# A change to a kernel

A Trainium2 kernel in raw Bass. Each change is traced through the code before it is run; then its result is given, and at the end why.

## The inputs

From the reference program:

~~~python
D_MODEL = 1024
BATCH = 1
SEQ = 128
DEPTH = 1
DEC_BATCH = 1
DEC_SEQ = 256
PAST_LEN = 128
GRID_W = 64
D_A = 256
D_B = 256
D_C = 512
D_MIX = D_A + D_B + D_C
N_HEADS_C = 4
HEAD_K = D_C // N_HEADS_C
HEAD_V = D_C // N_HEADS_C
CONV_A = 3
CONV_B = 31
CHUNK = 32
N_EXPERTS = 16
N_GROUPS = 4
EXPERTS_PER_GROUP = N_EXPERTS // N_GROUPS
TOP_K = 2
GROUP_SCORE_K = 2
D_EXPERT = 512
N_MOD = 6
EPS = 1e-6
MASK_VALUE = -1e9
IN_WIDTHS = (D_A, D_A, D_A, D_B, D_B, D_C, D_C, D_C, D_C, D_C)
D_IN = sum(IN_WIDTHS)
kernel_name = 'hybrid_conv_hgrn2_moe_prefix_flow_step'
_drawn_inputs = setup_inputs
def setup_inputs(seed: int = 0) -> dict:
    key = jax.random.key(seed)
    ks = jax.random.split(key, 26)
    nrm = lambda k, shape, s: jax.random.normal(k, shape, jnp.float32) * s
    return {
        'x_prompt': nrm(ks[0], (BATCH, SEQ, D_MODEL), 1.0),
        'x_sample': nrm(ks[1], (DEC_BATCH, DEC_SEQ, D_MODEL), 1.0),
        'state_hgrn': nrm(ks[2], (DEC_BATCH, DEPTH, 2, N_HEADS_C, HEAD_K, HEAD_V), 0.5),
        'c': nrm(ks[3], (DEC_BATCH, D_MODEL), 1.0),
        'c_ctx': nrm(ks[4], (D_MODEL,), 1.0),
        'norm_mix_g': 1.0 + nrm(ks[5], (DEPTH, D_MODEL), 0.02),
        'norm_ffn_g': 1.0 + nrm(ks[6], (DEPTH, D_MODEL), 0.02),
        'final_norm_g': 1.0 + nrm(ks[7], (D_MODEL,), 0.02),
        'w_ada': nrm(ks[8], (DEPTH, D_MODEL, N_MOD * D_MODEL), 0.5 * D_MODEL ** -0.5),
        'b_ada': nrm(ks[9], (DEPTH, N_MOD * D_MODEL), 0.02),
        'w_in': nrm(ks[10], (DEPTH, D_MODEL, D_IN), D_MODEL ** -0.5),
        'w_out': nrm(ks[11], (DEPTH, D_MIX, D_MODEL), D_MIX ** -0.5),
        'conv_a_w': nrm(ks[12], (DEPTH, CONV_A, D_A), CONV_A ** -0.5),
        'conv_b_w': nrm(ks[13], (DEPTH, CONV_B, D_B), CONV_B ** -0.5),
        'conv_b_b': nrm(ks[14], (DEPTH, D_B), 0.02),
        'ln_b_g': 1.0 + nrm(ks[15], (DEPTH, D_B), 0.02),
        'ln_b_b': nrm(ks[16], (DEPTH, D_B), 0.02),
        'lb_logits': nrm(ks[17], (2, DEPTH, D_C), 0.5),
        'gnorm_c_g': 1.0 + nrm(ks[18], (DEPTH, D_C), 0.02),
        'w_router': nrm(ks[19], (D_MODEL, N_EXPERTS), D_MODEL ** -0.5),
        'b_router': nrm(ks[20], (N_EXPERTS,), 0.01),
        'w_gate': nrm(ks[21], (DEPTH, N_EXPERTS, D_MODEL, D_EXPERT), D_MODEL ** -0.5),
        'w_up': nrm(ks[22], (DEPTH, N_EXPERTS, D_MODEL, D_EXPERT), D_MODEL ** -0.5),
        'w_down': nrm(ks[23], (DEPTH, N_EXPERTS, D_EXPERT, D_MODEL), D_EXPERT ** -0.5),
    }
def setup_inputs(seed=0):
    import zlib
    import numpy as np
    out = dict(_drawn_inputs(seed))
    spreads = {}
    factors = {'state_hgrn': 36.969,
     'norm_mix_g': 2.692,
     'norm_ffn_g': 3.11,
     'final_norm_g': 8.132,
     'conv_b_b': 3.428,
     'ln_b_g': 8.0,
     'ln_b_b': 5.768,
     'gnorm_c_g': 5.876}
    for name, (base, spread) in spreads.items():
        noise = np.random.default_rng([zlib.crc32(name.encode()), seed]).standard_normal(out[name].shape)
        drawn = base * np.exp(spread * noise) if base else spread * noise
        out[name] = __import__('jax').numpy.asarray(drawn.astype(out[name].dtype))
    for name, factor in factors.items():
        out[name] = (out[name] * factor).astype(out[name].dtype)
    return out
~~~

## The kernel

This version passes the check below. Parts that the changes do not touch are left out, as marked.

~~~python
from contextlib import ExitStack
import concourse.bass as bass
from concourse import mybir
F32 = mybir.dt.float32
F32R = mybir.dt.float32r
I32 = mybir.dt.int32
U8 = mybir.dt.uint8
ALU = mybir.AluOpType
ACT = mybir.ActivationFunctionType
AX = mybir.AxisListType.X
P = 128
D = 1024
J = D // P
CTX, LAT, GRID_W = 128, 256, 64
TOK = CTX + LAT
NT = TOK // P
# ... lines 17 to 22 left out
EXPERTS, GROUPS, PER_GROUP = 16, 4, 4
# ... lines 24 to 85 left out
def build(nc, x_prompt, x_sample, state_hgrn, c, c_ctx, norm_mix_g, norm_ffn_g, final_norm_g, w_ada, b_ada,
# ... lines 87 to 89 left out
    with ctx:
        def sb(name, shape, dt=F32):
            return ctx.enter_context(nc.sbuf_tensor(name, shape, dt))
        def sem(name):
            return ctx.enter_context(nc.semaphore(name))
# ... lines 95 to 97 left out
        lhs_hi = sb("lhs_hi", [P, 8 * TOK], F32R)
        lhs_lo = sb("lhs_lo", [P, 8 * TOK], F32R)
# ... lines 100 to 106 left out
        iota_row = sb("iota_row", [P, P])
# ... lines 108 to 124 left out
        sel_e = sb("sel_e", [P, EXPERTS])
        brt = sb("brt", [P, EXPERTS])
        gidx = sb("gidx", [P, GROUPS])
        eidx = sb("eidx", [P, EXPERTS])
# ... lines 129 to 147 left out
        place_t = sb("place_t", [P, NT, P], F32R)
# ... lines 149 to 173 left out
        ub = cut(area2, 6 * HW + 4 * TOK, 2, TOK)
        assert 6 * HW + 6 * TOK <= SECOND
        kt = cut(area2, 0, 4, HEADS, P)
        hn = cut(area2, 0, HEADS, TOK)
        hr = hn[0:HEADS, 0, :]
        og = cut(area2, HW, HEADS, TOK)
        s0 = cut(area2, 3 * HW, 2, HEADS * P)
        st_out_f = area2[:, 3 * HW + 1024:3 * HW + 1536]
        sf2 = cut(area2, 2 * HW, HEADS, P)
        sb1 = cut(area2, 2 * HW + 512, HEADS, P)
        st_out_b = area2[:, 2 * HW + 1024:2 * HW + 1536]
        xnt = cut(area2, 0, J, TOK)
        xn = cut(area1, 0, NT, D)
        junk = area1[:, NT * D:NT * D + D]
        int_a = area1[:, 5 * D:5 * D + P].bitcast(I32)
        int_b = area1[:, 5 * D + P:5 * D + 2 * P].bitcast(I32)
        int_c = area1[:, 5 * D + 2 * P:5 * D + 3 * P].bitcast(I32)
        cw = area1[:, 6 * D:6 * D + 256]
        gw = area1[:, 6 * D + 256:6 * D + 384]
        row_g1 = cut(rows, 0, 2, D)
        row_sh2 = cut(rows, 2 * D, 2, D)
        row_sc2 = cut(rows, 4 * D, 2, D)
        row_g2 = cut(area3, D, 2, D)
        row_g = area3[:, 3 * D:4 * D]
        h2 = cut(area4, 0, NT, D)
        h2t = cut(area4, NT * D, J, TOK)
        acc = cut(area4, NT * D, NT, D)
        sgate = area4[:, 0:FE]
        eact = area4[:, FE:2 * FE]
        y3 = cut(area4, 0, NT, D)
        rt = area4[:, 2 * NT * D:2 * NT * D + 11 * NT * EXPERTS]\
            .rearrange("p (k t e) -> p k t e", t=NT, e=EXPERTS)
        rpair = sb("rpair", [P, NT * GROUPS, 6])
        code = sb("code", [P, NT])
        codem = sb("codem", [P, NT, 4 * GROUPS])
        gates = sb("gates", [P, NT, EXPERTS + PER_GROUP])
        gsel4 = sb("gsel4", [P, NT, PER_GROUP])
        gate4 = sb("gate4", [P, PER_GROUP])
        bank = [ctx.enter_context(nc.psum_tensor(f"bank{i}", [P, 512], F32)) for i in range(8)]
        x_landed = [sem(f"x_landed{t}") for t in range(NT)]
        cond_landed, small_landed, rows_landed = sem("cond_landed"), sem("small_landed"), sem("rows_landed")
        w_landed = [sem(f"w_landed{i}") for i in range(NRAW)]
        state_landed, ffn_g_landed, final_g_landed = sem("state_landed"), sem("ffn_g_landed"), sem("final_g_landed")
# ... lines 217 to 223 stand in the diff
        std_ready, rstd_ready, xn_ready = sem("std_ready"), sem("rstd_ready"), sem("xn_ready")
        ssq_ready = sem("ssq_ready")
        par_ready, par_evac, lb_ready = sem("par_ready"), sem("par_evac"), sem("lb_ready")
        xt_ready, xt_evac = sem("xt_ready"), sem("xt_evac")
        h_ready, h_ready_pool, h_hi, h_lo = sem("h_ready"), sem("h_ready_pool"), sem("h_hi"), sem("h_lo")
        proj_act, proj_dve = sem("proj_act"), sem("proj_dve")
        gates_ready, tots_ready, prep_ready = sem("gates_ready"), sem("tots_ready"), sem("prep_ready")
        kc_ready, score_ready, s_merged = sem("kc_ready"), sem("score_ready"), sem("s_merged")
        q_step, k_step = sem("q_step"), sem("k_step")
        kt_ready, kt_evac, kv_ready, kv_out, state_ready = (sem("kt_ready"), sem("kt_evac"), sem("kv_ready"),
                                                            sem("kv_out"), sem("state_ready"))
        convb_step, conva_step = sem("convb_step"), sem("conva_step")
        ln_mean, ln_centred, ln_sq, ln_var, ln_std, ln_norm, ln_sig = (
            sem("ln_mean"), sem("ln_centred"), sem("ln_sq"), sem("ln_var"), sem("ln_std"), sem("ln_norm"),
            sem("ln_sig"))
        o_ready, o_sq, o_gated, o_sum = sem("o_ready"), sem("o_sq"), sem("o_gated"), sem("o_sum")
        o_std, o_rstd, o_spread, o_norm = sem("o_std"), sem("o_rstd"), sem("o_spread"), sem("o_norm")
        tile_done = sem("tile_done")
        y_hi, y_lo = sem("y_hi"), sem("y_lo")
        row_ready, row_act, row_dve = sem("row_ready"), sem("row_act"), sem("row_dve")
        x2_ready, h2_ready, h2t_ready, h2t_evac = sem("x2_ready"), sem("h2_ready"), sem("h2t_ready"), sem("h2t_evac")
        h2_hi, h2_lo = sem("h2_hi"), sem("h2_lo")
        logits_ready, shifted, exp_ready = sem("logits_ready"), sem("shifted"), sem("exp_ready")
        wr_zero, router_done, router_evac = sem("wr_zero"), sem("router_done"), sem("router_evac")
        group_ready, rank_ready, flag_ready = sem("group_ready"), sem("rank_ready"), sem("flag_ready")
        place_ready, gsel_ready, gather_ready, gather_evac = sem("place_ready"), sem("gsel_ready"), sem("gather_ready"), sem("gather_evac")
        spread_ready, hg_hi_ready, hg_lo_ready = sem("spread_ready"), sem("hg_hi_ready"), sem("hg_lo_ready")
        slot_gate, slot_gate_evac, turn_ready, turn_evac = (sem("slot_gate"), sem("slot_gate_evac"),
                                                            sem("turn_ready"), sem("turn_evac"))
        silu_ready, eact_ready, at_ready, at_hi_ready, at_lo_ready = (
            sem("silu_ready"), sem("eact_ready"), sem("at_ready"), sem("at_hi_ready"), sem("at_lo_ready"))
        ys_hi, ys_lo, comb_ready, comb_added = sem("ys_hi"), sem("ys_lo"), sem("comb_ready"), sem("comb_added")
        acc_zero, place_t_zero, x3_ready, y_ready = sem("acc_zero"), sem("place_t_zero"), sem("x3_ready"), sem("y_ready")
        ada_v = w_ada[0].rearrange("(p j) n -> p j n", j=J)
        win_v = w_in[0].rearrange("(p j) n -> p j n", j=J)
        x_tiles = [x_prompt[0], x_sample[0, 0:P, :], x_sample[0, P:2 * P, :]]
        y_tiles = [y_prompt[0], y_sample[0, 0:P, :], y_sample[0, P:2 * P, :]]
        def spread(vec, n):
            return bass.AP(vec.tensor, vec.offset, [[0, P], [1, n]])
        def front_source(x):
            if x[0] == "ada":
                _, a, half, i = x
                n0 = ADA[a][0] * D + half * 512
# ... lines 267 to 333 left out
        def block_total(one, tot, lev, half):
# ... lines 335 to 337 left out
            return v.rearrange("p h (n o) -> p h n o", o=1).broadcast_to([P, HEADS, n, 1 << lev])
# ... lines 339 to 342 left out
        def vec_place(dve, it):
            for t in range(NT):
                dve.tensor_scalar(place[:, t, :], iota_row[:], codem[:, t, bass.ds(it, 1)], None, ALU.is_equal)\
# ... lines 346 to 348 left out
        def pe_gather(pe, it, half, first=False):
# ... lines 350 to 353 left out
            for t in range(NT):
                x = slice(t * D + half * 512, t * D + (half + 1) * 512)
                pe.matmul(bank[6 + half][:], place[:, t, :], lhs_hi[:, x], start=(t == 0), stop=False)
                last = pe.matmul(bank[6 + half][:], place[:, t, :], lhs_lo[:, x], start=False, stop=(t == NT - 1))
            last.then_inc(gather_ready, 1)
        def act_gather(act, it, half):
            act.wait_ge(gather_ready, it * 2 + (half + 1))
            act.activation(hgf[:, half * 512:(half + 1) * 512], bank[6 + half][:], ACT.Copy)\
# ... lines 362 to 370 left out
        def act_spread(act, it, half):
            act.wait_ge(spread_ready, it * 2 + (half + 1))
            act.activation(hg_hi[:, 4 * half:4 * half + 4, :], bank[half][:].rearrange("p (j t) -> p j t", j=4),
                           ACT.Copy).then_inc(hg_hi_ready, 1)
        def vec_spread(dve, it, half):
            dve.wait_ge(hg_hi_ready, it * 2 + (half + 1))
            dve.tensor_tensor(hg_lo[:, 4 * half:4 * half + 4, :], bank[half][:].rearrange("p (j t) -> p j t", j=4),
                              hg_hi[:, 4 * half:4 * half + 4, :].bitcast(F32), ALU.subtract)\
# ... lines 379 to 390 left out
        def act_output(act, it):
            act.wait_ge(w_used, it * NG + NFS)
            for half in range(2):
                act.activation(ys_h[:, half * 512:(half + 1) * 512], bank[4 + half][:], ACT.Copy).then_inc(ys_hi, 1)
        def vec_output(dve, it, half):
            cols = slice(half * 512, (half + 1) * 512)
            dve.wait_ge(ys_hi, it * 2 + (half + 1))
            dve.tensor_tensor(ys_l[:, cols], bank[4 + half][:], ys_h[:, cols].bitcast(F32), ALU.subtract)\
                .then_inc(ys_lo, 1)
        def pe_combine(pe, it, t):
            if t == 0:
                pe.wait_ge(ys_lo, it * 2 + 2)
            for half in range(2):
                if t:
                    pe.wait_ge(comb_added, it * 6 + (2 * t + half - 1))
                cols = slice(half * 512, (half + 1) * 512)
                pe.matmul(bank[6 + half][:], place_t[:, t, :], ys_h[:, cols], start=True, stop=False)
                pe.matmul(bank[6 + half][:], place_t[:, t, :], ys_l[:, cols], start=False, stop=True)\
                    .then_inc(comb_ready, 1)
        def vec_combine(dve, it, t):
            for half in range(2):
                cols = slice(half * 512, (half + 1) * 512)
                dve.wait_ge(comb_ready, it * 6 + (2 * t + half + 1))
                dve.tensor_tensor(acc[:, t, cols], acc[:, t, cols], bank[6 + half][:], ALU.add)\
                    .then_inc(comb_added, 1)
        def act_group(act, it, g):
            def high(n):
                if n < NG:
                    act.wait_ge(w_landed[raw_slot(n)], it * (16 * NG // NRAW) + 16 * ((NFRONT + n) // NRAW + 1))
                    act.wait_ge(w_used, it * NG + (NFS + n - NSPLIT + 1))
                    act.activation(whi[:, split_slot(n), :], raw[:, raw_slot(n), :], ACT.Copy).then_inc(hi_ready, 1)
# ... lines 422 to 424 left out
            for n in range(NG):
                high(n + AHEAD)
                for e in range(PER_GROUP):
# ... lines 428 to 432 left out
                    if n == AT_AFTER[e] + 1:
                        act.wait_ge(at_ready, it * PER_GROUP + (e + 1))
                        act.activation(at_hi[:, e % 2], bank[3][:].rearrange("p (j s) -> p j s", j=4), ACT.Copy)\
                            .then_inc(at_hi_ready, 1)
                if n == TURN_AFTER + 1:
                    act.wait_ge(turn_ready, it + 1)
                    act.activation(place_t[:], bank[3][:, 0:TOK].rearrange("p (t s) -> p t s", t=NT), ACT.Copy)\
# ... lines 440 to 445 left out
        def pe_group(pe, it, g):
            for n in range(NG):
# ... lines 448 to 457 left out
                if what == "D":
                    for half in range(2):
                        w = slice(half * 512, (half + 1) * 512)
                        last = three(pe, bank[4 + half][:], at_hi[:, e % 2, i, :], at_lo[:, e % 2, i, :],
                                     whi[:, slot, w], wlo[:, slot, w], e == 0 and i == 0, e == 3 and i == 3)
                else:
# ... lines 464 to 466 left out
                    for jj in range(2):
                        j = 2 * i + jj
                        w = slice(jj * 512, (jj + 1) * 512)
# ... lines 470 to 496 left out
        def vec_group(dve, it, g):
            def low(n):
                if n < NG:
                    dve.wait_ge(hi_ready, it * NG + (NFS + n + 1))
                    dve.tensor_tensor(wlo[:, split_slot(n), :], raw[:, raw_slot(n), :],
                                      whi[:, split_slot(n), :].bitcast(F32), ALU.subtract).then_inc(lo_ready, 1)
            for n in range(AHEAD):
                low(n)
            for n in range(NG):
# ... lines 506 to 515 left out
                for e in range(PER_GROUP):
# ... lines 517 to 523 left out
                    if n == AT_AFTER[e] + 1:
                        dve.wait_ge(at_hi_ready, it * PER_GROUP + (e + 1))
                        dve.tensor_tensor(at_lo[:, e % 2], bank[3][:].rearrange("p (j s) -> p j s", j=4),
                                          at_hi[:, e % 2].bitcast(F32), ALU.subtract).then_inc(at_lo_ready, 1)
# ... lines 528 to 534 left out
        def modulate(eng, j, ready):
            eng.wait_ge(xt_evac, j + 1)
            for cond, cols in ((0, slice(0, CTX)), (1, slice(CTX, TOK))):
                eng.tensor_scalar(xnt[:, j, cols], xnt[:, j, cols], scl[:, j, cond:cond + 1],
                                  shf[:, j, cond:cond + 1], ALU.mult, ALU.add).then_inc(ready, 1)
# ... lines 540 to 552 left out
        def _(pool):
# ... lines 554 to 560 left out
            pool.affine_select(out=ident[:], in_=ident[:], compare_op=ALU.not_equal, fill=1.0, base=0,
                               pattern=[[-1, P]], channel_multiplier=1).then_inc(consts, 1)
            pool.memset(ones[:], 1.0).then_inc(consts, 1)
            pool.memset(eps[:], EPS).then_inc(consts, 1)
# ... lines 565 to 575 left out
            pool.wait_ge(consts, 1)
            chain(pool.tensor_tensor(sel_e[:], ident[:, 0:EXPERTS], ident[:, 32:32 + EXPERTS], ALU.add))
            for q in (2, 3):
                chain(pool.tensor_tensor(sel_e[:], sel_e[:], ident[:, 32 * q:32 * q + EXPERTS], ALU.add))
            chain(pool.iota(int_a, [[1, P]], base=0, channel_multiplier=0))
            chain(pool.iota(int_b, [[0, P]], base=0, channel_multiplier=1))
            pool.memset(upper[:], 1.0).then_inc(consts, 1)
            pool.memset(sel_h[:].rearrange("p a b -> p (a b)")[:, 0::HEADS + 1], 1.0).then_inc(consts, 1)
            pool.wait_ge(consts, 5)
            pool.affine_select(out=upper[:], in_=upper[:], compare_op=ALU.is_ge, fill=0.0, base=-1,
                               pattern=[[1, P]], channel_multiplier=-1).then_inc(consts, 1)
            for out, pattern, base in ((iota_row[:], [[1, P]], 0), (gidx[:], [[-1, GROUPS]], GROUPS),
                                       (eidx[:], [[-1, EXPERTS]], EXPERTS), (goff[:], [[TOK, GROUPS]], 0),
                                       (base_it[:], [[P, 4], [TOK, GROUPS]], 0)):
                pool.iota(out, pattern, base=base, channel_multiplier=0,
                          allow_small_or_imprecise_dtypes=True).then_inc(consts, 1)
# ... lines 592 to 596 left out
            for w in range(8):
# ... lines 598 to 601 left out
                pool.tensor_scalar(f, f, lbt[:, 3, w:w + 1], lbt[:, 2, w:w + 1], ALU.mult, ALU.add)\
# ... lines 603 to 625 left out
        def _(act):
# ... lines 627 to 634 left out
            act.dma_start(wr[:, :, 0:EXPERTS], w_router.rearrange("(p j) e -> p j e", j=J))\
                .then_inc(small_landed, 16)
            act.dma_start(brt[:], spread(b_router, EXPERTS)).then_inc(small_landed, 16)
# ... lines 638 to 643 left out
            act.wait_ge(consts, 3)
            act.activation(std[:, 0, :], ssq[:, 0, :], ACT.Sqrt, bias=eps[:], scale=1.0 / D).then_inc(std_ready, 1)
            act.wait_ge(par_ready, 3)
            act.activation(ct[:, 0, :], bank[4][:, 0:NROW], ACT.Copy).then_inc(par_evac, 1)
            act.activation(ct[:, 1, :], bank[4][:, 64:64 + NROW], ACT.Copy).then_inc(par_evac, 1)
            act.activation(gt[:], bank[4][:, 128:140], ACT.Copy).then_inc(par_evac, 1)
            act.wait_ge(lb_ready, 1)
            act.activation(lbt[:, 0, :], lbt[:, 0, :], ACT.Exp).then_inc(lb_ready, 1)
            def ada_evacuate(blk):
# ... lines 653 to 655 left out
                act.activation(part[:, slot, half * 512:(half + 1) * 512], bank[6 + blk % 2][:], ACT.Copy)\
# ... lines 657 to 663 left out
            for j in range(J):
                act.wait_ge(xt_ready, j + 1)
                act.activation(xnt[:, j, :], bank[j % 4][:, 0:TOK], ACT.Copy).then_inc(xt_evac, 1)
            ada_evacuate(2)
            ada_evacuate(3)
            def high(s, slot, landed, landed_at, free_at=None):
# ... lines 670 to 672 left out
                act.activation(whi[:, s, :], raw[:, slot, :], ACT.Copy).then_inc(hi_ready, 1)
# ... lines 674 to 680 left out
            for j in range(J):
# ... lines 682 to 687 left out
                act.activation(lhs_hi[:, j * TOK:(j + 1) * TOK], xnt[:, j, :], ACT.Copy).then_inc(h_hi, 1)
            def assemble_keys(lev):
# ... lines 690 to 703 left out
                act.activation(out, src, ACT.Copy).then_inc(kc_ready, 1)
# ... lines 705 to 712 left out
            for n in range(NWIN):
                high_front(n + 2)
                kind, h = WIN[n]
                if kind != "i":
                    act.wait_ge(w_used, n + 1)
                    ps = bank[n % 2][:, 0:TOK]
                    if kind in ("ff", "fb"):
                        d = kind == "fb"
                        act.activation((ff, fb)[d][:, h, :], ps, ACT.Sigmoid).then_inc(proj_act, 1)
                        act.activation(ak[:, int(d), h, :], ps, ACT.Sigmoid, scale=-1.0).then_inc(proj_act, 1)
# ... lines 723 to 728 left out
                    elif kind == "ac":
                        act.activation(ua[:, h, :], ps, ACT.Copy).then_inc(proj_act, 1)
                    elif kind == "ab":
                        act.activation(ab[:, h, :], ps, ACT.Copy).then_inc(proj_act, 1)
                elif h == 3:
                    act.wait_ge(w_used, n + 1)
                    for t in range(NT):
                        act.activation(v_tok[:, t, :], bank[2 + t][:], ACT.Copy).then_inc(proj_act, 1)
# ... lines 737 to 748 left out
            for k in range(4):
                act.activation(kt[:, k], bank[k][:].rearrange("p (h s) -> p h s", h=HEADS), ACT.Copy)\
                    .then_inc(kt_evac, 1)
            def y_high(k, m, src):
                act.activation(lhs_hi[:, m * TOK:(m + 1) * TOK], src, ACT.Copy).then_inc(y_hi, 1)
# ... lines 754 to 756 left out
            for d, out in ((0, st_out_f), (1, st_out_b)):
                act.wait_ge(kv_ready, d + 1)
                act.activation(out, bank[d][:], ACT.Copy).then_inc(kv_out, 1)
# ... lines 760 to 763 left out
            act.activation(ub[:, 0, :], bank[7][:, 0:TOK], ACT.Sqrt, bias=eps[:], scale=1.0 / 256).then_inc(ln_std, 1)
            for h in range(HEADS):
                act.wait_ge(o_ready, h + 1)
                act.activation(hn[:, h, :], bank[2 + h][:, 0:TOK], ACT.Square).then_inc(o_sq, 1)
            act.wait_ge(y_lo, 1)
            act.dma_start(row_g, spread(norm_ffn_g[0], D)).then_inc(ffn_g_landed, 16)
            act.wait_ge(o_sum, 1)
            act.activation(hr, bank[6][0:HEADS, 0:TOK], ACT.Sqrt, bias=eps[0:HEADS, :], scale=1.0 / P)\
                .then_inc(o_std, 1)
            for m in range(2):
                act.wait_ge(ln_norm, 5)
                act.activation(ub[:, m, :], yb[:, m, :], ACT.Sigmoid).then_inc(ln_sig, 1)
            for h in range(HEADS):
                act.wait_ge(o_norm, h + 1)
                y_high(2 + h, 4 + h, og[:, h, :])
            for m in range(2):
                act.wait_ge(ln_norm, 6 + m)
                y_high(6 + m, 2 + m, yb[:, m, :])
            def row_evacuate(r):
                v, cond, half = r // 4, r // 2 % 2, r % 2
                dst = {0: row_g1, 1: row_sh2, 3: row_g2}[v]
                act.wait_ge(row_ready, ROWS.index(r) + 1)
                src = bank[6 + r % 2] if r < 12 else bank[r - 12]
                act.activation(dst[:, cond, half * 512:(half + 1) * 512], src[:], ACT.Copy)\
                    .then_inc(row_act, 1)
            high_front(NWIN + 4)
            for r in range(0, 4):
                row_evacuate(r)
            for k in (5, 6, 7):
                high_front(NWIN + k)
            for r in range(4, 8):
                row_evacuate(r)
            act.wait_ge(row_dve, 4)
            act.dma_start(row_g, spread(final_norm_g, D)).then_inc(final_g_landed, 16)
            for t in range(NT):
                act.wait_ge(x2_ready, 2 * (2 * t + 2))
                act.activation(h2[:, t, :], xres[:, t, :], ACT.Square, accum_out=ssq[:, 1, t:t + 1])\
                    .then_inc(ssq_ready, 1)
                act.wait_ge(ssq_ready, NT + t + 1)
                act.activation(std[:, 1, t:t + 1], ssq[:, 1, t:t + 1], ACT.Sqrt, bias=eps[:], scale=1.0 / D)\
                    .then_inc(std_ready, 1)
            for t in range(NT):
                act.wait_ge(h2_ready, 2 * t + 2)
                for half in range(2):
                    act.wait_ge(h2t_ready, 2 * t + half + 1)
# ... lines 809 to 826 stand in the diff
                act_spread(act, 0, half)
            act.wait_ge(flag_ready, 1)
            done = passes(act)
            experts(act, act_group)
            act_output(act, done)
            for t in range(NT):
                act.wait_ge(x3_ready, X3_AHEAD + 2 * t + 1)
                act.activation(y3[:, t, :], xres[:, t, :], ACT.Square, accum_out=ssq[:, 2, t:t + 1])\
                    .then_inc(ssq_ready, 1)
                act.wait_ge(ssq_ready, 2 * NT + t + 1)
                act.activation(std[:, 2, t:t + 1], ssq[:, 2, t:t + 1], ACT.Sqrt, bias=eps[:], scale=1.0 / D)\
                    .then_inc(std_ready, 1)
        @block.tensor
        def _(pe):
            pe.wait_ge(csel_ready, 2)
            def ada_chunk(n, a, half, i):
                blk = 2 * a + half
                out = bank[6 + blk % 2]
                pe.wait_ge(w_landed[n % NRAW], 16 * (n // NRAW + 1))
                if i == 0 and blk >= 2:
                    pe.wait_ge(ada_evac, blk - 1)
                for jj in range(2):
                    j = 2 * i + jj
                    q = j % 4
                    last = pe.matmul(out[32 * q:32 * q + 32, :], csel[:, j, :],
                                     raw[:, n % NRAW, jj * 512:(jj + 1) * 512], start=(j < 4), stop=(j >= 4))
                last.then_inc(ada_used, 1)
            def modulation(a):
                pe.wait_ge(ada_evac, 2 * a + 2)
                if a == 0:
                    pe.wait_ge(par_evac, 3)
                for j in range(J):
                    last = pe.matmul(bank[5 - a][:, 2 * j:2 * j + 2], part[:, ADA[a][1], j::J],
                                     sel_t[:], start=True, stop=True)
                last.then_inc(mod_ready, 1)
            for n in range(8):
                ada_chunk(n, *FRONT[n][1:])
            pe.wait_ge(consts, 3)
            pe.wait_ge(const_step, NCHAIN)
            pe.wait_ge(rows_landed, 16 * 7)
            pe.transpose(bank[4][:, 0:NROW], cw[0:NROW, 0:P], ident[0:NROW, 0:NROW]).then_inc(par_ready, 1)
            pe.transpose(bank[4][:, 64:64 + NROW], cw[0:NROW, P:2 * P], ident[0:NROW, 0:NROW]).then_inc(par_ready, 1)
            pe.transpose(bank[4][:, 128:140], gw[0:12, :], ident[0:12, 0:12]).then_inc(par_ready, 1)
# ... lines 870 to 881 left out
            def scores(lev):
# ... lines 883 to 891 left out
                for t in range(NT):
                    if lev:
                        pe.wait_ge(s_merged, NT * (lev - 1) + t + 1)
                    for h in range(HEADS):
                        out = bank[2 + t][:, h * P:(h + 1) * P]
                        at = slice(t * P, (t + 1) * P)
# ... lines 898 to 908 left out
            def win_chunk(n):
# ... lines 910 to 913 left out
                if kind != "i":
# ... lines 915 to 922 left out
                    for j in range(J):
                        if n == 0:
                            pe.wait_ge(h_lo, j + 1)
                        w = slice(j * P, (j + 1) * P)
                        x = slice(j * TOK, (j + 1) * TOK)
                        last = three(pe, bank[n % 2][:, 0:TOK], whi[:, slot, w], wlo[:, slot, w],
                                     lhs_hi[:, x], lhs_lo[:, x], j == 0, j == J - 1)
                else:
                    for jj in range(2):
                        j = 2 * h + jj
                        w = slice(jj * 512, (jj + 1) * 512)
                        for t in range(NT):
                            x = slice(j * TOK + t * P, j * TOK + (t + 1) * P)
                            last = three(pe, bank[2 + t][:], lhs_hi[:, x], lhs_lo[:, x],
# ... lines 937 to 987 left out
            for h in range(HEADS):
                out = bank[2 + h]
                hs = slice(h * P, (h + 1) * P)
                if h < 2:
                    from_scores(h)
                for t in (1, 2):
                    at = slice(t * P, (t + 1) * P)
# ... lines 995 to 1020 left out
            def head_spread(h):
# ... lines 1022 to 1028 left out
                pe.matmul(bank[6 + h % 2][:, 0:TOK], ident[0:HEADS, h:h + 1].broadcast_to([HEADS, P]), hr,
                          start=True, stop=True).then_inc(o_spread, 1)
            def out_chunk(k, t):
                s, m = NWIN + k, WOUT[k]
                for half in range(2):
                    x = slice(m * TOK + t * P, m * TOK + (t + 1) * P)
                    w = slice(half * 512, (half + 1) * 512)
                    last = three(pe, bank[2 * t + half][:], lhs_hi[:, x], lhs_lo[:, x],
# ... lines 1037 to 1062 left out
            def turn_h2(t):
                pe.wait_ge(h2_ready, 2 * t + 2)
                for half in range(2):
                    for jj in range(4):
                        j = 4 * half + jj
                        last = pe.transpose(bank[2 * t + half][:, jj * P:(jj + 1) * P], h2[:, t, j::J], ident[:])
                    last.then_inc(h2t_ready, 1)
            def router(t):
# ... lines 1071 to 1074 left out
                at = slice(t * P, (t + 1) * P)
# ... lines 1076 to 1086 left out
            for t in range(NT):
                pe.wait_ge(router_evac, t + 1)
                last = pe.matmul(bank[7][:, t * EXPERTS:(t + 1) * EXPERTS], hgf[:, t * P:(t + 1) * P], sel_e[:],
# ... lines 1090 to 1095 left out
            pe.wait_ge(consts, 11)
# ... lines 1097 to 1105 left out
            pe.wait_ge(h2_lo, NT)
# ... lines 1107 to 1112 left out
            pe.wait_ge(place_t_zero, 1)
# ... lines 1114 to 1118 left out
        def _(dve):
            n_step = [0]
            def step(ins):
                n_step[0] += 1
                ins.then_inc(vec_step, 1)
                dve.wait_ge(vec_step, n_step[0])
            step(dve.memset(csel[:], 0.0))
# ... lines 1126 to 1130 left out
            step(dve.tensor_tensor(int_c, int_a, int_b, ALU.bitwise_xor))
# ... lines 1132 to 1140 left out
            dve.tensor_tensor(lbt[:, 0, :], gt[:, 4:12], gt[:, 4:12], ALU.subtract).then_inc(lb_ready, 1)
            dve.wait_ge(lb_ready, 2)
            step(dve.reciprocal(lbt[:, 1, :], lbt[:, 0, :]))
            dve.tensor_tensor(lbt[:, 1, :], lbt[:, 0, :], lbt[:, 1, :], ALU.mult).then_inc(lb_ready, 1)
            dve.wait_ge(lb_ready, 3)
            dve.tensor_tensor(lbt[:, 2, :], lbt[:, 1, :], lbt[:, 1, :], ALU.subtract).then_inc(lb_ready, 1)
            dve.wait_ge(lb_ready, 4)
            dve.tensor_scalar(lbt[:, 3, :], lbt[:, 2, :], -1.0, 1.0, ALU.mult, ALU.add).then_inc(lb_ready, 1)
            def per_cond(v):
                return v.rearrange("p (j o) -> p j o", o=1).broadcast_to([P, J, 2])
            dve.wait_ge(small_landed, 64)
            dve.wait_ge(mod_ready, 1)
            step(dve.tensor_tensor(scl[:], bank[5][:, 0:16].rearrange("p (j c) -> p j c", c=2),
                                   per_cond(bada[:, 1, :]), ALU.add))
            dve.scalar_tensor_tensor(out=scl[:], in0=scl[:], scalar=1.0, in1=per_cond(gmix[:]), op0=ALU.add,
                                     op1=ALU.mult).then_inc(mod_done, 1)
            def low(s, slot, at):
                dve.wait_ge(hi_ready, at)
                dve.tensor_tensor(wlo[:, s, :], raw[:, slot, :], whi[:, s, :].bitcast(F32), ALU.subtract)\
# ... lines 1160 to 1166 left out
            dve.tensor_tensor(shf[:], bank[4][:, 0:16].rearrange("p (j c) -> p j c", c=2),
                              per_cond(bada[:, 0, :]), ALU.add).then_inc(mod_done, 1)
            dve.wait_ge(mod_done, 2)
            def h_low(j):
                dve.wait_ge(h_hi, j + 1)
                x = slice(j * TOK, (j + 1) * TOK)
                dve.tensor_tensor(lhs_lo[:, x], xnt[:, j, :], lhs_hi[:, x].bitcast(F32), ALU.subtract)\
# ... lines 1174 to 1182 left out
            def merge(lev):
                for t in range(NT):
# ... lines 1185 to 1188 left out
                    else:
                        dve.wait_ge(s_merged, NT * (lev - 1) + t + 1)
                        mask = masks[:, lev - 1:lev, :].broadcast_to([P, HEADS, P])
# ... lines 1192 to 1204 left out
            def conv_b(first, last):
                for tap in range(first, last):
                    for m in range(2):
# ... lines 1208 to 1211 left out
                        if tap == 0:
                            dve.tensor_scalar(y, u, w_b(m, CONV_B // 2), extra(m, 0), ALU.mult, ALU.add)\
# ... lines 1214 to 1222 left out
                        dve.scalar_tensor_tensor(out=y[:, lo:hi], in0=u[:, lo + shift:hi + shift], scalar=w,
                                                 in1=y[:, lo:hi], op0=ALU.mult, op1=ALU.add)\
                            .then_inc(convb_step, 1)
            def conv_a():
                for m in range(2):
                    dve.tensor_scalar(ya[:, m, :], ua[:, m, :], w_a(m, 1), None, ALU.mult).then_inc(conva_step, 1)
                for d in (-1, 1):
                    for m in range(2):
# ... lines 1231 to 1235 left out
                        dve.scalar_tensor_tensor(out=rows_y[:, :, lo:hi], in0=rows_u[:, :, lo + d:hi + d],
                                                 scalar=w_a(m, 1 + d), in1=rows_y[:, :, lo:hi], op0=ALU.mult,
                                                 op1=ALU.add).then_inc(conva_step, 1)
                        lo, hi = max(0, -d), CTX - max(0, d)
                        dve.scalar_tensor_tensor(out=y[:, lo:hi], in0=u[:, lo + d:hi + d], scalar=w_a(m, 1 + d),
                                                 in1=y[:, lo:hi], op0=ALU.mult, op1=ALU.add)\
                            .then_inc(conva_step, 1)
            for n in range(NWIN):
# ... lines 1244 to 1250 left out
                if kind == "q":
# ... lines 1252 to 1255 left out
                    dve.tensor_tensor(ksum[:, h, :], ak[:, 0, h, :], ak[:, 1, h, :], ALU.add).then_inc(prep_ready, 1)
# ... lines 1257 to 1283 left out
            for m in range(2):
                dve.wait_ge(ln_mean, 1)
                dve.scalar_tensor_tensor(out=yb[:, m, :], in0=bank[6][:, 0:TOK], scalar=-1.0 / 256,
                                         in1=yb[:, m, :], op0=ALU.mult, op1=ALU.add).then_inc(ln_centred, 1)
# ... lines 1288 to 1291 left out
            def y_low(k, m, src):
                dve.wait_ge(y_hi, k + 1)
                x = slice(m * TOK, (m + 1) * TOK)
                dve.tensor_tensor(lhs_lo[:, x], src, lhs_hi[:, x].bitcast(F32), ALU.subtract).then_inc(y_lo, 1)
# ... lines 1296 to 1298 left out
            for d, (tot, t, old, new) in enumerate(((tot_f, 1, s0[:, 0, :], sf2), (tot_b, 2, s0[:, 1, :], sb1))):
                dve.wait_ge(kv_ready, 3 + d)
                for h in range(HEADS):
                    dve.scalar_tensor_tensor(out=new[:, h, :], in0=old[:, h * P:(h + 1) * P],
                                             scalar=totals(tot, LEVELS)[:, h, t:t + 1],
                                             in1=bank[2 + d][:, h * P:(h + 1) * P], op0=ALU.mult, op1=ALU.add)\
# ... lines 1305 to 1316 left out
            for m in range(2):
# ... lines 1318 to 1320 left out
                dve.tensor_scalar(yb[:, m, :], yb[:, m, :], extra(m, 1), extra(m, 2), ALU.mult, ALU.add)\
# ... lines 1322 to 1335 left out
                dve.wait_ge(ln_norm, 6 + m)
                y_low(6 + m, 2 + m, yb[:, m, :])
            low_front(NWIN + 4)
            low_front(NWIN + 5)
            dve.wait_ge(ffn_g_landed, 16)
            for r in range(8, 12):
                cond, half = r // 2 % 2, r % 2
                cols = slice(half * 512, (half + 1) * 512)
                dve.wait_ge(row_ready, ROWS.index(r) + 1)
                dve.scalar_tensor_tensor(out=row_sc2[:, cond, cols], in0=bank[6 + r % 2][:], scalar=1.0,
                                         in1=row_g[:, cols], op0=ALU.add, op1=ALU.mult).then_inc(row_dve, 1)
            low_front(NWIN + 6)
            low_front(NWIN + 7)
            def residual(t):
                if t < NT - 1:
                    dve.wait_ge(tile_done, t + 1)
                else:
                    dve.wait_ge(w_used, NFS)
                dve.wait_ge(row_act, 4)
                for half in range(2):
                    cols = slice(half * 512, (half + 1) * 512)
                    dve.tensor_tensor(h2[:, t, cols], bank[2 * t + half][:], row_g1[:, COND[t], cols], ALU.mult)\
                        .then_inc(x2_ready, 1)
                for half in range(2):
                    cols = slice(half * 512, (half + 1) * 512)
                    dve.wait_ge(x2_ready, 4 * t + half + 1)
                    dve.tensor_tensor(xres[:, t, cols], xres[:, t, cols], h2[:, t, cols], ALU.add)\
                        .then_inc(x2_ready, 1)
            def ffn_input(t):
                dve.wait_ge(row_dve, 4)
                dve.wait_ge(row_act, 8)
                dve.wait_ge(std_ready, 2 + t)
                dve.reciprocal(rstd[:, 1, t:t + 1], std[:, 1, t:t + 1]).then_inc(rstd_ready, 1)
                dve.wait_ge(rstd_ready, 2 + t)
                dve.scalar_tensor_tensor(out=h2[:, t, :], in0=xres[:, t, :], scalar=rstd[:, 1, t:t + 1],
                                         in1=row_sc2[:, COND[t], :], op0=ALU.mult, op1=ALU.mult)\
                    .then_inc(h2_ready, 1)
                dve.wait_ge(h2_ready, 2 * t + 1)
                dve.tensor_tensor(h2[:, t, :], h2[:, t, :], row_sh2[:, COND[t], :], ALU.add).then_inc(h2_ready, 1)
            residual(0)
            ffn_input(0)
            residual(1)
# ... lines 1378 to 1390 stand in the diff
                return rt[:, k, :, 0:1]
            def bc(k, n):
                return one(k).broadcast_to([P, NT, n])
            def table(t, n):
                return t[:].rearrange("p (o n) -> p o n", o=1).broadcast_to([P, NT, n])
            logits = bank[7][:, 0:NT * EXPERTS].rearrange("p (t e) -> p t e", e=EXPERTS)
            dve.wait_ge(logits_ready, 1)
            step(dve.tensor_reduce(one(1), logits, AX, ALU.max))
            dve.tensor_tensor(r3(0), logits, bc(1, EXPERTS), ALU.subtract).then_inc(shifted, 1)
            dve.wait_ge(exp_ready, 1)
            step(dve.tensor_reduce(one(1), r3(0), AX, ALU.add))
            step(dve.reciprocal(one(1), one(1)))
            step(dve.tensor_tensor(r3(0), r3(0), bc(1, EXPERTS), ALU.mult))
            step(dve.tensor_tensor(r3(2), r3(0), table(brt, EXPERTS), ALU.add))
            v = rt[:, 2].rearrange("p t (g e) -> p (t g) e", g=GROUPS)
            at = 0
            for far in (1, 2, 3):
                m = PER_GROUP - far
                ins = dve.tensor_tensor(rpair[:, :, at:at + m], v[:, :, 0:m], v[:, :, far:PER_GROUP], ALU.add)
                at += m
                n_step[0] += 1
                ins.then_inc(vec_step, 1)
            dve.wait_ge(vec_step, n_step[0])
            gs = rt[:, 4].rearrange("p t e -> p (t e)")[:, 0:NT * GROUPS]
            gs3 = gs.rearrange("p (t g) -> p t g", g=GROUPS)
            step(dve.tensor_reduce(gs.rearrange("p (a o) -> p a o", o=1), rpair[:], AX, ALU.max))
            def first_max(out, values, scratch, m, order, n):
                step(dve.tensor_reduce(one(m), values, AX, ALU.max))
                step(dve.tensor_tensor(scratch, values, bc(m, n), ALU.is_equal))
                step(dve.tensor_tensor(scratch, scratch, table(order, n), ALU.mult))
                step(dve.tensor_reduce(one(m), scratch, AX, ALU.max))
                return dve.tensor_tensor(out, scratch, bc(m, n), ALU.is_equal)
            first_max(r3(3, GROUPS), gs3, r3(5, GROUPS), 1, gidx, GROUPS).then_inc(group_ready, 1)
            dve.wait_ge(group_ready, 1)
            ing = rt[:, 3, :, 0:GROUPS].rearrange("p t (g o) -> p t g o", o=1)\
                .broadcast_to([P, NT, GROUPS, PER_GROUP])
            four = lambda k: rt[:, k].rearrange("p t (g e) -> p t g e", g=GROUPS)
            step(dve.tensor_tensor(four(6), four(2), ing, ALU.mult))
            step(dve.tensor_scalar(r3(7, GROUPS), r3(3, GROUPS), 1e9, -1e9, ALU.mult, ALU.add))
            out_of = rt[:, 7, :, 0:GROUPS].rearrange("p t (g o) -> p t g o", o=1)\
# ... lines 1431 to 1438 stand in the diff
            step(dve.tensor_tensor(r3(10, GROUPS), r3(10, GROUPS), r3(3, GROUPS), ALU.mult))
            step(dve.tensor_reduce(code[:].rearrange("p (t o) -> p t o", o=1), r3(10, GROUPS), AX, ALU.add))
            step(dve.tensor_tensor(codem[:], code[:].rearrange("p (t o) -> p t o", o=1)
                                   .broadcast_to([P, NT, 4 * GROUPS]),
# ... lines 1443 to 1448 stand in the diff
            step(dve.reciprocal(one(1), one(1)))
            step(dve.tensor_tensor(gates[:, :, 0:EXPERTS], r3(8), bc(1, EXPERTS), ALU.mult))
            step(dve.tensor_copy(gates[:, :, EXPERTS:], gates[:, :, 0:PER_GROUP]))
            vec_gates(dve, 0)
            step(dve.tensor_reduce(flagf[:], bank[5][:, 0:GROUPS], AX, ALU.max))
            dve.tensor_scalar(flag[:], flagf[:], float(P), None, ALU.is_gt).then_inc(flag_ready, 1)
            for half in range(2):
                vec_spread(dve, 0, half)
            vec_slot_gate(dve, 0)
            dve.wait_ge(acc_zero, 1)
            done = passes(dve)
            experts(dve, vec_group)
            dve.wait_ge(row_act, 12)
            dve.wait_ge(final_g_landed, 16)
            def x3(out, a, b, op):
                n_x3[0] += 1
                dve.tensor_tensor(out, a, b, op).then_inc(x3_ready, 1)
                dve.wait_ge(x3_ready, n_x3[0])
            n_x3 = [0]
            x3(acc[:, 0, :], acc[:, 0, :], row_g2[:, COND[0], :], ALU.mult)
            x3(xres[:, 0, :], xres[:, 0, :], acc[:, 0, :], ALU.add)
            assert n_x3[0] == X3_AHEAD
            for half in range(2):
                vec_output(dve, done, half)
            def last_output(t):
                if t == 0:
                    for half in range(2):
                        cols = slice(half * 512, (half + 1) * 512)
                        dve.wait_ge(comb_ready, done * 6 + (half + 1))
                        dve.tensor_tensor(acc[:, 0, cols], bank[6 + half][:], row_g2[:, COND[0], cols], ALU.mult)\
                            .then_inc(comb_added, 1)
                    dve.wait_ge(comb_added, done * 6 + 2)
                else:
                    vec_combine(dve, done, t)
                    dve.wait_ge(comb_added, done * 6 + (2 * t + 2))
                    x3(acc[:, t, :], acc[:, t, :], row_g2[:, COND[t], :], ALU.mult)
                n_x3[0] += 1
                dve.tensor_tensor(xres[:, t, :], xres[:, t, :], acc[:, t, :], ALU.add).then_inc(x3_ready, 1)
            def final_norm(t):
                dve.wait_ge(std_ready, 1 + NT + t + 1)
                dve.reciprocal(rstd[:, 2, t:t + 1], std[:, 2, t:t + 1]).then_inc(rstd_ready, 1)
                dve.wait_ge(rstd_ready, 1 + NT + t + 1)
                dve.scalar_tensor_tensor(out=y3[:, t, :], in0=xres[:, t, :], scalar=rstd[:, 2, t:t + 1],
# ... lines 1492 to 1517 left out
~~~

## The check

Each version is built for the chip and then run in the instruction-level simulator with its race detector on. The run must end, and the outputs must be finite and agree with the reference within bounds. A version can fail by a data race, a semaphore race, a deadlock, NaN or inf, wrong values, a read of memory that it has not written, or a refusal by the build. The simulator fills memory that was never written with NaN and refuses most reads of bytes that still belong to an earlier tile.

## Change 1, to the kernel above

~~~diff
--- before.py
+++ after.py
@@ -217,7 +217,7 @@
         bias_landed = [sem(f"bias_landed{i}") for i in range(4)]
         state_stored, y_stored = sem("state_stored"), sem("y_stored")
         consts, const_step, masks_ready = sem("consts"), sem("const_step"), sem("masks_ready")
-        act_step, vec_step, pool_step = sem("act_step"), sem("vec_step"), sem("pool_step")
+        vec_step = sem("vec_step")
         hi_ready, lo_ready, w_used = sem("hi_ready"), sem("lo_ready"), sem("w_used")
         ada_used, ada_evac, mod_ready, mod_done = sem("ada_used"), sem("ada_evac"), sem("mod_ready"), sem("mod_done")
         csig_ready, csel_ready = sem("csig_ready"), sem("csel_ready")
@@ -809,18 +809,20 @@
                     act.activation(h2t[:, 4 * half:4 * half + 4, t * P:(t + 1) * P],
                                    bank[2 * t + half][:].rearrange("p (j t) -> p j t", j=4), ACT.Copy)\
                         .then_inc(h2t_evac, 1)
-                act.activation(lhs_hi[:, t * D:(t + 1) * D].rearrange("q (j p) -> q j p", j=J),
-                               h2[:, t, :].rearrange("q (p j) -> q j p", j=J), ACT.Copy).then_inc(h2_hi, 1)
             for t in range(NT):
                 act.wait_ge(router_done, t + 1)
                 act.activation(hgf[:, t * P:(t + 1) * P], bank[ROUTER_BANK[t]][:, 0:P], ACT.Copy)\
                     .then_inc(router_evac, 1)
-            act.activation(place_t[:], lhs_hi[:, 0:TOK].bitcast(F32).rearrange("p (t s) -> p t s", t=NT),
-                           ACT.Copy, scale=0.0).then_inc(place_t_zero, 1)
             act.wait_ge(shifted, 1)
             act.activation(rt[:, 0], rt[:, 0], ACT.Exp).then_inc(exp_ready, 1)
             for r in range(12, 16):
                 row_evacuate(r)
+            for t in range(NT):
+                act.activation(lhs_hi[:, t * D:(t + 1) * D].rearrange("q (j p) -> q j p", j=J),
+                               h2[:, t, :].rearrange("q (p j) -> q j p", j=J), ACT.Copy).then_inc(h2_hi, 1)
+            act.wait_ge(consts, 11)
+            act.activation(place_t[:], iota_row[:].rearrange("p (o n) -> p o n", o=1).broadcast_to([P, NT, P]),
+                           ACT.Copy, scale=0.0).then_inc(place_t_zero, 1)
             for half in range(2):
                 act_gather(act, 0, half)
             for half in range(2):
@@ -1378,13 +1380,6 @@
             residual(2)
             ffn_input(1)
             ffn_input(2)
-            for t in range(NT):
-                dve.wait_ge(h2_hi, t + 1)
-                x = slice(t * D, (t + 1) * D)
-                dve.tensor_tensor(lhs_lo[:, x].rearrange("q (j p) -> q j p", j=J),
-                                  h2[:, t, :].rearrange("q (p j) -> q j p", j=J),
-                                  lhs_hi[:, x].bitcast(F32).rearrange("q (j p) -> q j p", j=J), ALU.subtract)\
-                    .then_inc(h2_lo, 1)
             def r3(k, n=EXPERTS):
                 return rt[:, k, :, 0:n]
             def one(k):
@@ -1431,8 +1426,6 @@
                 .broadcast_to([P, NT, GROUPS, PER_GROUP])
             step(dve.tensor_tensor(four(6), four(6), out_of, ALU.add))
             step(first_max(r3(8), r3(6), r3(5), 1, eidx, EXPERTS))
-            step(dve.scalar_tensor_tensor(out=r3(6), in0=r3(8), scalar=-3e9, in1=r3(6), op0=ALU.mult, op1=ALU.add))
-            step(first_max(r3(9), r3(6), r3(5), 1, eidx, EXPERTS))
             dve.wait_ge(rank_ready, 1)
             rank = bank[7][:, 0:NT * GROUPS].rearrange("p (t g) -> p t g", g=GROUPS)
             step(dve.tensor_tensor(r3(10, GROUPS), rank, table(goff, GROUPS), ALU.add))
@@ -1443,6 +1436,15 @@
                                    base_it[:].rearrange("p (o n) -> p o n", o=1).broadcast_to([P, NT, 4 * GROUPS]),
                                    ALU.subtract))
             vec_place(dve, 0)
+            for t in range(NT):
+                dve.wait_ge(h2_hi, t + 1)
+                x = slice(t * D, (t + 1) * D)
+                dve.tensor_tensor(lhs_lo[:, x].rearrange("q (j p) -> q j p", j=J),
+                                  h2[:, t, :].rearrange("q (p j) -> q j p", j=J),
+                                  lhs_hi[:, x].bitcast(F32).rearrange("q (j p) -> q j p", j=J), ALU.subtract)\
+                    .then_inc(h2_lo, 1)
+            step(dve.scalar_tensor_tensor(out=r3(6), in0=r3(8), scalar=-3e9, in1=r3(6), op0=ALU.mult, op1=ALU.add))
+            step(first_max(r3(9), r3(6), r3(5), 1, eidx, EXPERTS))
             step(dve.tensor_tensor(r3(8), r3(8), r3(9), ALU.add))
             step(dve.tensor_tensor(r3(8), r3(8), r3(0), ALU.mult))
             step(dve.tensor_reduce(one(1), r3(8), AX, ALU.add))
~~~

### Trace

1. Hunks in order.
   - Semaphores: `act_step` and `pool_step` are no longer created; `vec_step` stays.
   - ACT: the three `lhs_hi` copies (`h2_hi`) leave the h2t loop and now follow `row_evacuate(12..15)`.
   - ACT: the `place_t` zeroing moves there too, reads `iota_row` instead of `lhs_hi`, and gains `act.wait_ge(consts, 11)`.
   - DVE: the `lhs_lo` loop (`h2_lo`) moves from after `ffn_input(2)` to after `vec_place(dve, 0)`.
   - DVE: the second-expert pair on `r3(6)`, `r3(9)` and `r3(5)` moves behind that loop.

2. Does anything still name the removed semaphores? The printed DVE helper uses `vec_step`, and PE waits on `const_step` for the Pool `chain`. No printed line uses `act_step` or `pool_step`. The body of `chain` is left out.

3. Do the moved ACT copies lose the wait that covers `h2`? The remaining loop still executes `act.wait_ge(h2_ready, 2 * t + 2)` for t = 0, 1, 2, which is 2, 4, 6. ACT passes 6 before the new loop. `ffn_input` increments twice per tile, so 6 is the full count and all three tiles have landed.

4. Is the overwrite of `lhs_hi` and `lhs_lo` safe against PE's w_out reads? `residual(2)` waits `w_used, NFS`, and `h2_ready` 6 follows on DVE through semaphore waits. ACT's writes come after that. DVE's `lhs_lo` writes come later on its own queue and behind `h2_hi`.

5. Does an alias overwrite `h2` before the later reads? `sgate` and `eact` lie at the start of `area4`, over `h2`. ACT reaches `experts` only after `act_gather`, whose `gather_ready` comes from PE after `pe.wait_ge(h2_lo, NT)`. That count of 3 means that DVE's reads are done, and each of them waited for ACT's `h2_hi`. `acc` and `h2t` start at `NT*D`, past `h2`.

6. The new operand: `iota_row[:]` is [128,128], viewed [128,1,128] and broadcast to [128,3,128], the shape of `place_t`. It is an SBUF read with a zero step in a later dimension, and the partition dimension is unchanged. The values are 0..127, so `scale=0.0` gives exact zeros, and the output is F32R as before.

7. Is `iota_row` written when `consts` reaches 11? The printed increments are ident 1, ones 2, eps 3, upper memset 4, sel_h 5, upper select 6, then five iotas 7 to 11. `iota_row` is the seventh, and 11 needs all of them. PE has the same threshold. Pool's constants do not depend on this ACT point in the printed lines.

8. Does delaying `h2_hi` create a cycle? ACT now needs, in order: `router_done` 3, `shifted`, then `row_ready` for rows 12..15. DVE increments `shifted` right after `logits_ready`, before it waits for `h2_hi`. `logits_ready` needs the `router_evac` copies, which ACT makes before waiting for `shifted`.

9. DVE then needs `exp_ready` (from ACT, right after `shifted`), `group_ready` (its own) and `rank_ready` before it reaches `h2_hi`. PE's `wait_ge(h2_lo, NT)` stands after `wait_ge(consts, 11)`, with left-out lines between them. Does PE issue the rank matmuls and rows 12..15 before that wait? Those statements are left out. Row results sit in banks 0..3, of which `act_spread` later reuses banks 0 and 1 for halves 0 and 1, and ACT evacuates the rows before `act_gather`. This matches rows and rank preceding the gather; no printed line contradicts it.

10. With that order the chain runs: rows evacuated, `h2_hi` 1..3, zeroing, `place_ready`, `h2_lo` 1..3, gather, `act_gather`. PE's `place_t_zero` wait stands after its `h2_lo` wait, and ACT zeroes before waiting for the gather. No printed edge closes backwards.

11. Moved routing arithmetic: do `r3(6)`, `r3(8)`, `r3(5)` or `one(1)` change in between? The intervening lines write `r3(10)`, `code`, `codem`, `place` and `lhs_lo`. `r3(6)` keeps its masked scores and `r3(8)` its first choice. The pair still precedes `r3(8) + r3(9)`, with each result awaited through `step`. `codem` depends on group rank, not on `r3(9)`.

12. Does the earlier rank read change bank 7 ordering? DVE reads rank in bank 7 under `rank_ready`, then `step`s through to `codem`. PE's gather into bank 7 needs the `h2_lo` increments, which DVE issues after those awaited steps. The write therefore comes after the read.

13. Weighing: the riskiest new access is the late `lhs_hi`/`lhs_lo` split feeding the gather, closed by `h2_ready` 6, `h2_hi` and `pe.wait_ge(h2_lo, NT)`. The residual risk is a cycle through PE's left-out order of rows and rank. No printed line shows a fault, so the forecast is a pass.

Verdict before the run: it passes the check (chance of passing: 84 in 100).

### Result

The version passed the check.

## Why change 1 passed

A near version failed with a data race:

~~~text
RaceCondition: Single-core race (core 0)
READ(lhs_hi) without proper synchronization with prior op WRITE(lhs_hi) which is Activation instruction #184, but this READ is only synchronized with Activation instructions through #178.
Prior Instruction I-1400 : ACT Activation out=[dt.float32r@lhs_hi_set:[[3072, 128], [1, 1024]]] in=[dt.float32@back2_set:[[8704, 128], [1, 8], [8, 128]], 0, 1, 0] func=ActivationFunctionType.Copy  update:S[h2_hi]++1
Current Instruction I-1403 : ACT Activation out=[dt.float32r@place_t_set:[[384, 128], [1, 384]]] in=[dt.float32@lhs_hi_set:[[3072, 128], [1, 384]], 0, 0, 0] func=ActivationFunctionType.Copy  update:S[place_t_zero]++1
~~~

From that version to this one:

~~~diff
--- before.py
+++ after.py
@@ -218,5 +218,5 @@
         state_stored, y_stored = sem("state_stored"), sem("y_stored")
         consts, const_step, masks_ready = sem("consts"), sem("const_step"), sem("masks_ready")
-        act_step, vec_step, pool_step = sem("act_step"), sem("vec_step"), sem("pool_step")
+        vec_step = sem("vec_step")
         hi_ready, lo_ready, w_used = sem("hi_ready"), sem("lo_ready"), sem("w_used")
         ada_used, ada_evac, mod_ready, mod_done = sem("ada_used"), sem("ada_evac"), sem("mod_ready"), sem("mod_done")
@@ -821,5 +821,6 @@
                 act.activation(lhs_hi[:, t * D:(t + 1) * D].rearrange("q (j p) -> q j p", j=J),
                                h2[:, t, :].rearrange("q (p j) -> q j p", j=J), ACT.Copy).then_inc(h2_hi, 1)
-            act.activation(place_t[:], lhs_hi[:, 0:TOK].bitcast(F32).rearrange("p (t s) -> p t s", t=NT),
+            act.wait_ge(consts, 11)
+            act.activation(place_t[:], iota_row[:].rearrange("p (o n) -> p o n", o=1).broadcast_to([P, NT, P]),
                            ACT.Copy, scale=0.0).then_inc(place_t_zero, 1)
             for half in range(2):
~~~

The easiest place to break was the zeroing of `place_t`. The change puts it on the Activation queue directly behind the three `lhs_hi` copies. With the old source, `lhs_hi[:, 0:TOK]`, it would read what that engine has just written with no wait between.

The near version did so. Its message names the pair: I-1400 writes 1024 elements of `lhs_hi` (likely t = 0, since I-1403 follows three places later) and I-1403 reads 384. The read was ordered only through Activation #178, the write was #184. The rule comes from the message: queue order on the Activation engine does not order one activation's read after another's write.

This version reads `iota_row[:]` behind `act.wait_ge(consts, 11)`. The five iotas bring the printed increments from 6 to 11, and `iota_row` is the seventh, so it has landed. With `scale=0.0` its finite values give zeros.

In the passing kernel before the change the same `lhs_hi` read stood behind the `router_done` waits. The t = 0 copy preceded the `h2t_evac` copies of later tiles on the same queue, so the router's completion likely covered it; the router's waits are left out. Whether the near version would go wrong on a chip is not run.

The trace in hindsight. The forecast was right. Step 7 decided it: the printed `consts` increments come to 11 with `iota_row` seventh, and the added wait asks for 11. That count rests on no further `consts` increment in the left-out lines. Step 13 named the late `lhs_hi`/`lhs_lo` split as the riskiest access; the trace never asked what the old `lhs_hi` source would have met in the new place, which is the race the near version showed. Steps 8, 9 and 10 leaned on left-out PE lines for `logits_ready`, `rank_ready` and the order of rows 12 to 15; the pass settles that no cycle closes there in the simulator.

To carry over. When copies move on an engine's queue to just before another instruction of that engine, check whether that instruction reads their output and which semaphore wait stands between. If its source is changed to avoid this, count the new source's increments up to the wait's value.
